# Reordered opening loads and an early activation-table load in the projection phase; the causal mask of the prompt's forgetting attention moved from score matmuls to a GPSIMD select on the exponentials

A Trainium2 kernel in raw Bass, reviewed for correctness before it was run.

## The reference

~~~python
import math
import jax, jax.numpy as jnp
from jax import lax
import numpy as np
D_MODEL = 1024
BATCH = 1
SEQ = 2048
DEPTH = 1
DEC_BATCH = 8
DEC_SEQ = 16
PAST_LEN = 1024
CHUNK = 64
Q_BLOCK = 128
HD = 64
FOX_HEADS = 8
FOX_WIDTH = FOX_HEADS * HD
DIFF_HEADS = 4
DIFF_WIDTH = DIFF_HEADS * 2 * HD
N_BUCKETS = 32
MAX_DISTANCE = 128
NORM_EPS = 1e-6
SCALE = HD ** -0.5
NEG_INF = -1e30
_SIZES = (FOX_WIDTH, FOX_WIDTH, FOX_WIDTH, FOX_WIDTH, FOX_HEADS,
          DIFF_WIDTH, DIFF_WIDTH, DIFF_WIDTH, DIFF_WIDTH, D_MODEL, D_MODEL)
IN_WIDTH = sum(_SIZES)
SPLIT_POINTS = tuple(sum(_SIZES[:i + 1]) for i in range(len(_SIZES) - 1))
kernel_name = "fox_diffattn_gated_hybrid_stream_step"
def rmsnorm(x, g):
    xf = x.astype(jnp.float32)
    y = xf * lax.rsqrt(jnp.mean(xf * xf, axis=-1, keepdims=True) + NORM_EPS) * g.astype(jnp.float32)
    return y.astype(x.dtype)
def t5_bucket(rel):
    nb = N_BUCKETS // 2
    side = jnp.where(rel > 0, nb, 0)
    n = jnp.abs(rel)
    max_exact = nb // 2
    large = max_exact + (jnp.log(jnp.maximum(n, 1).astype(jnp.float32) / max_exact)
                         / math.log(MAX_DISTANCE / max_exact) * (nb - max_exact)).astype(jnp.int32)
    large = jnp.minimum(large, nb - 1)
    return side + jnp.where(n < max_exact, n, large)
def sweep_queries(fn, qpos, *q_args):
    T = qpos.shape[0]
    if T <= Q_BLOCK or T % Q_BLOCK != 0:
        return fn(qpos, *q_args)
    nb = T // Q_BLOCK
    blk = lambda a: jnp.moveaxis(a.reshape(a.shape[0], nb, Q_BLOCK, *a.shape[2:]), 1, 0)
    out = lax.map(lambda args: fn(*args), (qpos.reshape(nb, Q_BLOCK),) + tuple(blk(a) for a in q_args))
    out = jnp.moveaxis(out, 0, 1)
    return out.reshape(out.shape[0], T, *out.shape[3:])
def _layer(x, past_fk, past_fv, past_fl, past_dk, past_dv, norm_g, w_in, b_f,
           lq1, lk1, lq2, lk2, subln_g, w_up_f, w_up_d, w_o, rel_bias, lambda_init):
    B, T, _ = x.shape
    P = past_fk.shape[1]
    dt = x.dtype
    f32 = jnp.float32
    h = rmsnorm(x, norm_g)
    proj = h @ w_in
    fq, fk, fv, fz, fl, dq, dk, dv, dz, ga, gb = jnp.split(proj, SPLIT_POINTS, axis=-1)
    fq = fq.reshape(B, T, FOX_HEADS, HD)
    fk = fk.reshape(B, T, FOX_HEADS, HD)
    fv = fv.reshape(B, T, FOX_HEADS, HD)
    logf = jax.nn.log_sigmoid((fl + b_f).astype(f32))
    dq = dq.reshape(B, T, DIFF_HEADS, 2, HD)
    dk = dk.reshape(B, T, DIFF_HEADS, 2, HD)
    dv = dv.reshape(B, T, DIFF_HEADS, 2 * HD)
    qpos = P + jnp.arange(T, dtype=jnp.int32)
    kpos = jnp.arange(P + T, dtype=jnp.int32)
    kf = jnp.concatenate([past_fk, fk], axis=1).astype(f32)
    vf = jnp.concatenate([past_fv, fv], axis=1).astype(f32)
    cum = lax.cumsum(jnp.concatenate([past_fl.astype(f32), logf], axis=1), axis=1)
    ck = jnp.swapaxes(cum, 1, 2)
    cq = cum[:, P:]
    def fox_block(qp, q, c):
        s = jnp.einsum('bqhd,bkhd->bhqk', q.astype(f32), kf) * SCALE
        s = s + jnp.swapaxes(c, 1, 2)[..., :, None] - ck[:, :, None, :]
        s = jnp.where(kpos[None, :] <= qp[:, None], s, NEG_INF)
        p = jax.nn.softmax(s, axis=-1)
        return jnp.einsum('bhqk,bkhd->bqhd', p, vf)
    of = sweep_queries(fox_block, qpos, fq, cq)
    kd = jnp.concatenate([past_dk, dk], axis=1).astype(f32)
    vd = jnp.concatenate([past_dv, dv], axis=1).astype(f32)
    lam = (jnp.exp(jnp.sum(lq1.astype(f32) * lk1.astype(f32)))
           - jnp.exp(jnp.sum(lq2.astype(f32) * lk2.astype(f32))) + lambda_init)
    table = rel_bias.astype(f32)
    def diff_block(qp, q):
        s = jnp.einsum('bqhmd,bkhmd->bhmqk', q.astype(f32), kd) * SCALE
        bias = table[t5_bucket(kpos[None, :] - qp[:, None])]
        s = s + jnp.transpose(bias, (2, 0, 1))[None, :, None]
        mask = (kpos[None, :] // CHUNK) <= (qp[:, None] // CHUNK)
        s = jnp.where(mask, s, NEG_INF)
        p = jax.nn.softmax(s, axis=-1)
        a = p[:, :, 0] - lam * p[:, :, 1]
        return jnp.einsum('bhqk,bkhe->bqhe', a, vd)
    od = sweep_queries(diff_block, qpos, dq)
    od = rmsnorm(od, subln_g) * (1.0 - lambda_init)
    yf = of.reshape(B, T, FOX_WIDTH).astype(dt) * jax.nn.silu(fz)
    yd = od.reshape(B, T, DIFF_WIDTH).astype(dt) * jax.nn.silu(dz)
    merged = jax.nn.sigmoid(ga) * (yf @ w_up_f) + jax.nn.sigmoid(gb) * (yd @ w_up_d)
    out = x + merged @ w_o
    return out, (fk, fv, logf.astype(dt), dk, dv)
def setup_inputs(seed: int = 0) -> dict:
    key = jax.random.key(seed)
    ks = jax.random.split(key, 24)
    nrm = lambda k, shape, s=1.0: jax.random.normal(k, shape, jnp.float32) * s
    return {
        "x_prompt": nrm(ks[0], (BATCH, SEQ, D_MODEL)),
        "x_sample": nrm(ks[1], (DEC_BATCH, DEC_SEQ, D_MODEL)),
        "cache_fox_k": nrm(ks[2], (DEPTH, DEC_BATCH, PAST_LEN, FOX_HEADS, HD)),
        "cache_fox_v": nrm(ks[3], (DEPTH, DEC_BATCH, PAST_LEN, FOX_HEADS, HD)),
        "cache_fox_logf": jax.nn.log_sigmoid(3.0 + nrm(ks[4], (DEPTH, DEC_BATCH, PAST_LEN, FOX_HEADS))),
        "cache_diff_k": nrm(ks[5], (DEPTH, DEC_BATCH, PAST_LEN, DIFF_HEADS, 2, HD)),
        "cache_diff_v": nrm(ks[6], (DEPTH, DEC_BATCH, PAST_LEN, DIFF_HEADS, 2 * HD)),
        "norm_in_g": 1.0 + nrm(ks[7], (DEPTH, D_MODEL), 0.05),
        "w_in": nrm(ks[8], (DEPTH, D_MODEL, IN_WIDTH), D_MODEL ** -0.5),
        "b_forget": 3.0 + nrm(ks[9], (DEPTH, FOX_HEADS), 0.5),
        "lambda_q1": nrm(ks[10], (DEPTH, HD), 0.1),
        "lambda_k1": nrm(ks[11], (DEPTH, HD), 0.1),
        "lambda_q2": nrm(ks[12], (DEPTH, HD), 0.1),
        "lambda_k2": nrm(ks[13], (DEPTH, HD), 0.1),
        "subln_g": 1.0 + nrm(ks[14], (DEPTH, 2 * HD), 0.05),
        "w_up_fox": nrm(ks[15], (DEPTH, FOX_WIDTH, D_MODEL), FOX_WIDTH ** -0.5),
        "w_up_diff": nrm(ks[16], (DEPTH, DIFF_WIDTH, D_MODEL), DIFF_WIDTH ** -0.5),
        "w_o": nrm(ks[17], (DEPTH, D_MODEL, D_MODEL), D_MODEL ** -0.5),
        "rel_bias": nrm(ks[18], (N_BUCKETS, DIFF_HEADS), 0.5),
        "final_norm_g": 1.0 + nrm(ks[19], (D_MODEL,), 0.05),
    }
def reference(x_prompt, x_sample, cache_fox_k, cache_fox_v, cache_fox_logf, cache_diff_k, cache_diff_v,
              norm_in_g, w_in, b_forget, lambda_q1, lambda_k1, lambda_q2, lambda_k2, subln_g,
              w_up_fox, w_up_diff, w_o, rel_bias, final_norm_g):
    hp, hs = x_prompt, x_sample
    Bp = x_prompt.shape[0]
    dt = x_prompt.dtype
    new_p, new_s = [], []
    for l in range(DEPTH):
        lambda_init = 0.8 - 0.6 * math.exp(-0.3 * l)
        w = (norm_in_g[l], w_in[l], b_forget[l], lambda_q1[l], lambda_k1[l], lambda_q2[l], lambda_k2[l],
             subln_g[l], w_up_fox[l], w_up_diff[l], w_o[l], rel_bias, lambda_init)
        hp, st_p = _layer(hp,
                          jnp.zeros((Bp, 0, FOX_HEADS, HD), dt), jnp.zeros((Bp, 0, FOX_HEADS, HD), dt),
                          jnp.zeros((Bp, 0, FOX_HEADS), dt),
                          jnp.zeros((Bp, 0, DIFF_HEADS, 2, HD), dt), jnp.zeros((Bp, 0, DIFF_HEADS, 2 * HD), dt),
                          *w)
        hs, st_s = _layer(hs, cache_fox_k[l], cache_fox_v[l], cache_fox_logf[l], cache_diff_k[l], cache_diff_v[l], *w)
        new_p.append(st_p)
        new_s.append(st_s)
    y_prompt = rmsnorm(hp, final_norm_g)
    y_sample = rmsnorm(hs, final_norm_g)
    stk = lambda states, i: jnp.stack([s[i] for s in states], axis=0)
    fox_k_p, fox_v_p, fox_logf_p, diff_k_p, diff_v_p = (stk(new_p, 0), stk(new_p, 1), stk(new_p, 2), stk(new_p, 3), stk(new_p, 4))
    fox_k_s, fox_v_s, fox_logf_s, diff_k_s, diff_v_s = (stk(new_s, 0), stk(new_s, 1), stk(new_s, 2), stk(new_s, 3), stk(new_s, 4))
    return (y_prompt, y_sample, fox_k_p, fox_v_p, fox_logf_p, diff_k_p, diff_v_p,
            fox_k_s, fox_v_s, fox_logf_s, diff_k_s, diff_v_s)
_drawn_inputs = setup_inputs
def setup_inputs(seed=0):
    import zlib
    import numpy as np
    out = dict(_drawn_inputs(seed))
    spreads = {}
    factors = {'cache_fox_logf': 4.818, 'lambda_q1': 8.0, 'lambda_q2': 3.144, 'subln_g': 4.587}
    for name, (base, spread) in spreads.items():
        noise = np.random.default_rng([zlib.crc32(name.encode()), seed]).standard_normal(out[name].shape)
        drawn = base * np.exp(spread * noise) if base else spread * noise
        out[name] = __import__('jax').numpy.asarray(drawn.astype(out[name].dtype))
    for name, factor in factors.items():
        out[name] = (out[name] * factor).astype(out[name].dtype)
    return out
~~~

## The kernel before

This version passed the check below.

Parts that the change does not touch are left out, as marked.

~~~python
import collections
import itertools
import math
from contextlib import ExitStack
import numpy as np
import concourse.bass as bass
from concourse import mybir
F32 = mybir.dt.float32
F32R = mybir.dt.float32r
BF16 = mybir.dt.bfloat16
ALU = mybir.AluOpType
ACT = mybir.ActivationFunctionType
AX = mybir.AxisListType
D_MODEL, SEQ, DEC_BATCH, DEC_SEQ, PAST = 1024, 2048, 8, 16, 1024
HD, FOX_HEADS, DIFF_HEADS = 64, 8, 4
WIDTH = 512
N_BUCKETS, MAX_DISTANCE = 32, 128
EPS = 1e-6
NEG = -1e30
LAMBDA_INIT = 0.8 - 0.6 * math.exp(-0.3 * 0)
P = 128
TOKENS = SEQ + DEC_BATCH * DEC_SEQ
TILES = TOKENS // P
PROMPT_TILES = SEQ // P
DK = D_MODEL // P
COL = dict(fq=0, fk=512, fv=1024, fz=1536, fl=2048, dq=2056, dk=2568, dv=3080, dz=3592, ga=4104, gb=5128)
# ... lines 27 to 30 left out
class Scope:
    def __init__(self, nc, ctx, prefix, keep):
        self.nc, self.ctx, self.prefix, self.keep = nc, ctx, prefix, keep
    def sb(self, name, shape, dt=F32):
        return self.ctx.enter_context(self.nc.sbuf_tensor(self.prefix + name, shape, dt))
    def ps(self, name, shape, dt=F32):
        return self.ctx.enter_context(self.nc.psum_tensor(self.prefix + name, shape, dt))
    def sem(self, name):
        sem = self.nc.alloc_semaphore(name=self.prefix + name)
        self.keep.append(sem)
        return sem
PASSES = [[(0, 512), (512, 512)], [(0, 384), (384, 384), (768, 384)]]
PASS_COLS = [1024, 1152]
PASS_PROMPT = [7, 9]
PAIRS = [(0, 4), (1, 5, 2, 6, 3, 7)]
def qkv(kinds, fts):
    return [(kind, COL[("d" if ft >= 4 else "f") + kind] + ft % 4 * P, ft) for ft in fts for kind in kinds]
COLUMNS = [("f", COL["fl"], 0)] + qkv("qkv", PAIRS[0])
# ... lines 49 to 51 left out
NT = len(COLUMNS)
NG = 2 * NT
def project(nc, d, keep, link):
    s = Scope(nc, None, "p_", keep)
    KT, KEYS, SEQS = KEY_TILES_S, PAST + DEC_SEQ, 4
# ... lines 57 to 88 left out
    with ExitStack() as space:
# ... lines 90 to 104 left out
        with ExitStack() as first:
            t_ = Scope(nc, first, "t_", keep)
            BH = DEC_BATCH * FOX_HEADS
# ... lines 108 to 111 left out
            cumS = t_.sb("cumS", [BH, PAST + DEC_SEQ])
            rb = t_.sb("rb", [N_BUCKETS, DIFF_HEADS])
            rbw = t_.sb("rbw", [N_BUCKETS, DIFF_HEADS, P])
            hot = t_.sb("hot", [N_BUCKETS, 2, REL])
            wide = t_.sb("wide", [P, 2, DIFF_HEADS, REL])
            band = t_.sb("band", [P, 2, DIFF_HEADS, BAND])
# ... lines 118 to 124 left out
    yield
    const_in, eps_set = s.sem("const_in"), s.sem("eps_set")
    x_in = [s.sem(f"x_in{i}") for i in range(3)]
    squared, rooted, inverted, scaled = (s.sem(n) for n in ("squared", "rooted", "inverted", "scaled"))
# ... lines 129 to 136 left out
    f_act, f_dve, lf_out, lf_stored = s.sem("f_act"), s.sem("f_dve"), s.sem("lf_out"), s.sem("lf_stored")
    past_in, past_turned, line_made, new_in, nckS_stored = (s.sem(n) for n in (
        "past_in", "past_turned", "line_made", "new_in", "nckS_stored"))
    bucket_in, rbw_made, wide_ready, wide_taken, wide_out, band_in, band_step, band_stored = (s.sem(n) for n in (
        "bucket_in", "rbw_made", "wide_ready", "wide_taken", "wide_out", "band_in", "band_step", "band_stored"))
    lfT_in, cum_step, nck_stored = s.sem("lfT_in"), s.sem("cum_step"), s.sem("nck_stored")
    k_in = [s.sem(f"k_in{b}") for b in range(SEQS)]
    small_in, v_in, sel_in, set_made = s.sem("small_in"), s.sem("v_in"), s.sem("sel_in"), s.sem("set_made")
    scored, added, maxed, weighed = (s.sem(n) for n in ("scored", "added", "maxed", "weighed"))
    v_inverted, v_summed, rows_made, merged, o_made, o_stored = (s.sem(n) for n in (
        "v_inverted", "v_summed", "rows_made", "merged", "o_made", "o_stored"))
    finished = s.sem("finished")
    kind_of = lambda g: COLUMNS[g % NT][0]
    pass_of = lambda g: g // NT
    chunks = lambda g: PASSES[pass_of(g)]
    tiles_of = lambda p: PASS_COLS[p] // P
    evictor = lambda g: "act" if kind_of(g) in "qzg" else "dve"
    groups = lambda g: [(t0, min(4, tiles_of(pass_of(g)) - t0)) for t0 in range(0, tiles_of(pass_of(g)), 4)]
    def events():
        out = [("X", 0), ("LW", 0), ("X", 1), ("X", 2), ("LW", 1), ("N", 0), ("W", 0), ("N", 1)]
        def head(t):
            return [("H", t, 0), ("H", t, 1)]
        for t in range(4):
            if t + 3 < 8:
                out.append(("X", t + 3))
            out += [("N", t + 2)] if t + 2 < 8 else []
            out += head(t)
            if t == 1:
                out.append(("W", 1))
        out += [("M", 0, 0), ("X", 7), ("N", 6)] + head(4) + [("V", 0, 0), ("M", 1, 0), ("N", 7)] + head(5) + [("V", 1, 0)]
        out += head(6) + head(7) + [("M", 0, 1), ("V", 0, 1), ("LW", 2), ("M", 1, 1), ("V", 1, 1), ("W", 2), ("LW", 3), ("R", 1), ("S", 1)]
        side = collections.defaultdict(list)
        def at(g, c, *items):
            side[g, c].extend(items)
        at(2, 0, ("F", 0, 0), ("B0",))
        for i in range(8):
            at(2 + i // 2, i % 2, ("B1", i))
        at(2, 1, ("F", 0, 1))
        at(3, 0, ("F", 0, 2))
        at(4, 0, ("F", 0, 3))
# ... lines 177 to 191 left out
        at(NT + 10, 0, ("C3",))
        slot = lambda n: (NT + n // 3, n % 3)
        for n in range(UNITS):
            s0 = FIRST_SLOT + STRIDE * n
# ... lines 196 to 228 left out
    UNITS, FIRST_SLOT, STRIDE = 16, 4, 7
    EVENTS = events()
# ... lines 231 to 258 left out
    for g in rows_at:
        rows_before[g] = max([rows_at[o] for o in rows_at if o < g] + [0])
    last_chunk = lambda g: (g, len(chunks(g)) - 1)
    OP = 1152
    PASS0 = max(acc_at[a] for a in acc_at if a[0] < NT) + 1
    S_SMALL, S_V = 16 * 11, 16 * 5
# ... lines 265 to 271 left out
    def x_rows(t):
        if t == 7:
            return d["x_sample"].rearrange("b t m -> (b t) m")
        tile = t if t < 7 else t - 1
        return d["x_prompt"][0, tile * P:(tile + 1) * P, :]
    def h_cols(t):
        p = t // 8 if t < 8 else 1
        at = t if p == 0 else t - 8
        return p, slice(at * P, (at + 1) * P)
    def prompt_cols(p):
        return slice(0, 7 * P) if p == 0 else slice(7 * P, SEQ)
    def sync(sp):
        sp.dma_start(ident[:], d["ident"]).then_inc(const_in, 16)
        sp.dma_start(bias, d["b_forget"].rearrange("a h -> h a")).then_inc(const_in, 16)
        for ev_ in EVENTS:
            what = ev_[0]
            if what == "X":
                t = ev_[1]
                if t >= 3:
                    sp.wait_ge(scaled, t - 2)
                sp.dma_start(x[:, t % 3, :], x_rows(t)).then_inc(x_in[t % 3], 16)
                if t == 0:
                    sp.dma_start(gain[:], d["norm_in_g"].to_broadcast([P, D_MODEL])).then_inc(const_in, 16)
            elif what == "LW":
                g = ev_[1]
                if g >= 2:
                    sp.wait_ge(lo_made, g - 1)
                col = COLUMNS[g % NT][1]
                sp.dma_start(raw[:, g % 2], d["w_in"][0, :, col:col + P].rearrange("(k p) n -> p k n", p=P)).then_inc(w_in_[g % 2], 16)
                if g == 1:
                    sp.dma_start(rb[:], d["rel_bias"]).then_inc(bucket_in, 16)
                    sp.dma_start(hot[:], d["buckets"]).then_inc(bucket_in, 16)
                    for b in range(DEC_BATCH):
                        sp.dma_start(past[:, :, b, :], d["cache_fox_logf"][0, b].rearrange("(t p) h -> p t h", p=P)).then_inc(past_in, 16)
            elif what == "S":
                g = ev_[1]
                kind, p, ft = kind_of(g), pass_of(g), COLUMNS[g % NT][2]
                n_p = PASS_PROMPT[p] * P
                if kind in "zg":
                    sp.wait_ge(taken["act"], taken_at[last_chunk(g)])
                    dst = d[kind + "T"]
                    sp.dma_start(dst[ft, :, prompt_cols(p)], ev[:, g % 2, 0:n_p]).then_inc(stored[g % 2], 16)
                    if p == 0:
                        sp.dma_start(dst[ft, :, SEQ:TOKENS], ev[:, g % 2, n_p:n_p + P]).then_inc(stored[g % 2], 16)
                elif kind in "qk":
                    sp.wait_ge(taken[evictor(g)], taken_at[last_chunk(g)])
# ... lines 318 to 461 left out
    def evict(eng, g, c):
# ... lines 463 to 480 left out
        elif kind == "f":
            last = nc.vector.tensor_scalar(fl[pass_of(g)][:, at:at + n], src[0:FOX_HEADS], bias, None, ALU.add)
        else:
            last = nc.vector.tensor_copy(dst, src)
        last.then_inc(taken[evictor(g)], 1)
    def gpsimd(pool):
        for ev_ in EVENTS:
            if ev_[0] == "R":
# ... lines 489 to 493 left out
                    pool.wait_ge(split_stored, 32 * (n - 1))
                src = ev[:, g % 2, 0:n_p]
                nc.gpsimd.tensor_scalar(ev_hi[:, 0:n_p], src, 1.0, 1.0, ALU.mult, ALU.mult).then_inc(split_hi_made, 1)
                pool.wait_ge(split_hi_made, n)
                nc.gpsimd.tensor_tensor(ev_lo[:, 0:n_p], src, ev_hi[:, 0:n_p].bitcast(F32), ALU.subtract).then_inc(split_lo_made, 1)
                pool.wait_ge(split_lo_made, n)
            elif ev_[0] == "ATT":
                if ev_[1] == ("I", 0):
                    quiet(pool)
                link["attention"]["gpsimd"](pool, [ev_[1]])
        pool.wait_ge(finished, 1)
    def scalar(act):
        act.wait_ge(eps_set, 2)
        for ev_ in EVENTS:
            what = ev_[0]
            if what == "W":
                g = ev_[1]
                act.wait_ge(w_in_[g % 2], 16 * (g // 2 + 1))
                if g >= 2:
                    act.wait_ge(summed, acc_at[last_chunk(g - 2)] + 1)
                nc.scalar.copy(w_hi[g % 2][:], raw[:, g % 2]).then_inc(hi_made, 1)
            elif what == "N":
                t = ev_[1]
                act.wait_ge(x_in[t % 3], 16 * (t // 3 + 1))
                if t >= 2:
# ... lines 519 to 521 left out
                act.wait_ge(squared, t + 1)
                nc.scalar.activation(root[:, t:t + 1], ms[:, t:t + 1], ACT.Sqrt, bias=eps).then_inc(rooted, 1)
            elif what == "H":
                t, half = ev_[1:]
# ... lines 526 to 556 left out
            elif what == "Q":
                n = ev_[1]
                act.wait_ge(maxed, n + 1)
                if n:
                    act.wait_ge(turned, turn_at["E", n - 1, 2] + 1)
                    act.wait_ge(v_inverted, n)
                nc.scalar.activation(e_s[:], tab[:, 0:KEYS], ACT.Exp, bias=s_stat[:, 0:1], accum_out=s_stat[:, 1:2]).then_inc(weighed, 1)
            elif what == "C1":
                act.wait_ge(past_turned, 2)
                nc.scalar.copy(line[:, 0:PAST], tab[0:BH, 0:PAST]).then_inc(line_made, 1)
    def vector(dve):
        nc.vector.memset(eps, EPS).then_inc(eps_set, 1)
        nc.vector.memset(one, 1.0).then_inc(eps_set, 1)
        dve.wait_ge(const_in, 48)
        for ev_ in EVENTS:
            what = ev_[0]
# ... lines 573 to 628 left out
            elif what == "B0":
                dve.wait_ge(bucket_in, 32)
                nc.vector.tensor_copy(rbw[:], rb[:].rearrange("b (h a) -> b h a", a=1)
                                      .to_broadcast([N_BUCKETS, DIFF_HEADS, P])).then_inc(rbw_made, 1)
# ... lines 633 to 636 left out
            elif what == "C1":
                dve.wait_ge(line_made, 1)
                dve.wait_ge(new_in, 16 * DEC_BATCH)
                nc.vector.tensor_copy(cumS[:, 0:1], line[:, 0:1]).then_inc(line_made, 1)
                dve.wait_ge(line_made, 2)
                nc.vector.tensor_tensor_scan(cumS[:], one[0:BH].to_broadcast([BH, PAST + DEC_SEQ]), line[:], 0.0,
                                             ALU.mult, ALU.subtract).then_inc(line_made, 2)
            elif what == "B3":
                i = ev_[1]
                if i == 0:
                    dve.wait_ge(band_in, 16 * 2 * DIFF_HEADS)
                    nc.vector.memset(band[0:HD, 0, :, BAND - HD:BAND], NEG)
                    nc.vector.memset(band[HD:P, 1, :, 0:HD], NEG).then_inc(band_step, 1)
                    dve.wait_ge(band_step, 1)
                    nc.vector.tensor_copy(part[0][:], band[:]).then_inc(band_step, 1)
# ... lines 652 to 689 left out
            elif what == "Q":
# ... lines 691 to 693 left out
                if not diff:
                    tail = add[:, PAST:KEYS]
                    nc.vector.tensor_tensor(tail, tail, causal, ALU.add).then_inc(added, 1)
                    dve.wait_ge(added, 2 * n + 1)
                dve.wait_ge(scored, n + 1)
# ... lines 699 to 736 left out
    def tensor(pe):
        pe.wait_ge(const_in, 48)
        def turn_slot(ev_):
            n = turn_at[ev_]
# ... lines 741 to 743 left out
        for ev_ in EVENTS:
# ... lines 745 to 847 left out
            elif what == "B1":
# ... lines 849 to 851 left out
                else:
                    pe.wait_ge(wide_taken, i)
                nc.tensor.matmul(tab[:, 1024:1024 + REL], rbw[:, i % 4, :], hot[:, i // 4, :], start=True, stop=True).then_inc(wide_ready, 1)
            elif what == "C0":
                half = ev_[1]
                pe.wait_ge(past_in, 16 * DEC_BATCH)
                for t in range(4 * half, 4 * half + 4):
                    last = nc.tensor.transpose(tab[0:BH, t * P:(t + 1) * P], past[:, t, :, :].rearrange("p b h -> p (b h)"), ident[:])
# ... lines 860 to 863 left out
MERGE_N = 384
MERGE_EVEN = 5
MERGE_LAST = TOKENS - MERGE_EVEN * MERGE_N
N_DIFF = 4
STAGED = 8
def merge(nc, d, keep, link):
    s = Scope(nc, None, "e_", keep)
    N = MERGE_N
    HALF = D_MODEL // 2
# ... lines 873 to 880 left out
    with ExitStack() as space:
# ... lines 882 to 899 left out
        U = [[s.ps(f"U{i}{j}", [P, 512]) for j in range(2)] for i in range(2)]
# ... lines 901 to 917 left out
    CH = MERGE_EVEN + 1
# ... lines 919 to 921 left out
    ROWS = [(c, tt) for c in range(CH) for tt in range(rows_of(c))]
    row_at = {r: n for n, r in enumerate(ROWS)}
    WEIGHTS = [(h, k) for h in range(2) for k in range(DK)]
    NW = len(WEIGHTS)
    NH = NW // 2
# ... lines 927 to 1006 left out
    EARLY = early()
    EVENTS = events()
    Y_KIND = [("d", 0), ("d", 1), ("f", 0), ("f", 1), ("d", 2), ("f", 2), ("d", 3), ("f", 3)]
# ... lines 1010 to 1031 left out
    def sync(sp, events):
        att = link["attention"]
        for ev_ in events:
            what = ev_[0]
            if what == "I":
                sp.dma_start(gcol, d["subln_g"].rearrange("a p -> p a")).then_inc(const_in, 16)
                att["pair_done"](sp)
            elif what == "LW":
# ... lines 1040 to 1070 left out
            elif what == "LG":
# ... lines 1072 to 1076 left out
                for side in range(2):
                    sp.dma_start(pair[:, dt % 2, side, 0:width(c)], d["gT"][side * DK + dt, :, tokens(c)]).then_inc(pair_in[dt % 2], 16)
    def gpsimd(pool, events):
        for ev_ in events:
            if ev_[0] == "I":
                nc.gpsimd.memset(eps, EPS).then_inc(const_set, 1)
                nc.gpsimd.memset(ones[:], 1.0 / P).then_inc(const_set, 1)
                pool.dma_start(gain[:], d["final_norm_g"].rearrange("(a n) -> a n", a=1).to_broadcast([P, D_MODEL])).then_inc(gain_in, 16)
            elif ev_[0] == "W":
                n = ev_[1]
                if n < NH:
                    pool.wait_ge(raw_in[n % STAGED], 16)
                    nc.gpsimd.tensor_scalar(up_part(up_hi, n), staged(n), 1.0, 1.0, ALU.mult, ALU.mult).then_inc(up_hi_pool, 1)
                    pool.wait_ge(up_hi_pool, n + 1)
                else:
# ... lines 1092 to 1110 left out
    def scalar(act, events):
        for ev_ in events:
# ... lines 1113 to 1133 left out
            elif what == "MN":
# ... lines 1135 to 1137 left out
                act.wait_ge(mean_made, g + 1)
                nc.scalar.activation(bank, bank, ACT.Ln, bias=eps).then_inc(logged, 1)
                act.wait_ge(logged, g + 1)
                nc.scalar.activation(bank, bank, ACT.Exp, scale=-0.5).then_inc(rooted, 1)
# ... lines 1142 to 1169 left out
    def vector(dve, events):
        for ev_ in events:
            what = ev_[0]
            if what == "SQ" and ev_[1:] == (0, 0):
                dve.wait_ge(const_in, 16)
                nc.vector.tensor_scalar(gcol, gcol, 1.0 - LAMBDA_INIT, None, ALU.mult).then_inc(gcol_set, 1)
                dve.wait_ge(gcol_set, 1)
# ... lines 1177 to 1251 left out
    def tensor(pe, events):
        for ev_ in events:
# ... lines 1254 to 1286 left out
            elif what == "O":
# ... lines 1288 to 1303 left out
                last.then_inc(o_done, 1)
    link["merge"] = dict(early=EARLY, sync=sync, gpsimd=gpsimd, scalar=scalar, vector=vector, tensor=tensor)
    yield dict(rest=EVENTS, finish=finish)
KEY_TILES_S = PAST // P
BAND = 2 * P
REL = 3 * P
# ... lines 1310 to 1321 left out
QUERIES = 4 * P
BLOCKS = SEQ // QUERIES
CHUNK_KEYS = 1024
def prompt_attention(nc, d, keep, link):
    s = Scope(nc, None, "a_", keep)
    MAPS = 2
    FT = 8
    pair_of = lambda f: f // 2 + 4 * (f % 2)
    ROW_C = HD + 2
    E_SLOTS, W_SLOTS = 6, 3
    with ExitStack() as space:
        s.ctx = space
        maps = [[[s.sb(f"{n}_0{m}", [P, SEQ], F32R) for m in range(MAPS)] for n in ("q1", "k1", "q2", "k2")]]
    yield
    with ExitStack() as space:
        s.ctx = space
        with ExitStack() as small:
            s.ctx = small
            with ExitStack() as early:
                lam_prod = Scope(nc, early, "a_", keep).sb("lam_prod", [P, 2, HD])
            nmax, total = s.sb("nmax", [P, 2, 2, 8]), s.sb("total", [P, 2, 2, 8])
            nm, gap, log_sum, const = (s.sb(n, [P, 2, 8]) for n in ("nm", "gap", "log_sum", "const"))
            scaled_sum = s.sb("scaled_sum", [P, 2, 8])
            c_hi, c_lo = s.sb("c_hi", [8, P], F32R), s.sb("c_lo", [8, P], F32R)
            ident, ident16 = s.sb("ident", [P, P]), s.sb("ident16", [P, P], BF16)
            lam_in, lam = s.sb("lam_in", [P, 4, HD]), s.sb("lam", [P, 8])
            causal = s.sb("causal", [P, 2, P], BF16)
            v = [s.sb("v0", [P, PROMPT_TILES, P])]
            link["v0"] = v[0]
        s.ctx = space
        s.sb("space", [P, 6 * D_MODEL])
        maps.append([[s.sb(f"{n}_1{m}", [P, SEQ], F32R) for m in range(MAPS)] for n in ("q1", "k1", "q2", "k2")])
        q1, k1, q2, k2 = ([maps[f][n] for f in range(2)] for n in range(4))
        e = s.sb("e", [P, E_SLOTS, MAPS, QUERIES])
        w = s.sb("w", [P, W_SLOTS, QUERIES])
        o = s.sb("o", [P, 2, QUERIES])
        v.append(s.sb("v1", [P, PROMPT_TILES, P]))
        band = s.sb("band", [P, 2, 3, BAND], BF16)
        sa = [s.ps(f"sa{i}", [P, CHUNK_KEYS]) for i in range(2)]
        cT = s.ps("cT", [P, 512])
        op = s.ps("op", [P, QUERIES])
        sb_ = [s.ps(f"sb{m}", [P, QUERIES]) for m in range(MAPS)]
    yield
    maps_in = [[s.sem(f"maps_in{f}{m}") for m in range(MAPS)] for f in range(2)]
    side_in, v_in = ([s.sem(f"{n}{f}") for f in range(2)] for n in ("side_in", "v_in"))
    const_in, const_set = s.sem("const_in"), s.sem("const_set")
    ones_set, causal_set = [s.sem(f"ones_set{f}") for f in range(2)], s.sem("causal_set")
    a_scored, a_maxed, a_summed = s.sem("a_scored"), s.sem("a_maxed"), s.sem("a_summed")
    f_dve, f_act, c_turned = s.sem("f_dve"), s.sem("f_act"), s.sem("c_turned")
    c_in = [s.sem(f"c_in{i}") for i in range(2)]
    b_scored, e_made, w_made, multiplied = (s.sem(n) for n in ("b_scored", "e_made", "w_made", "multiplied"))
    o_made = s.sem("o_made")
    stored = [s.sem(f"stored{i}") for i in range(2)]
    NB = FT * BLOCKS
    A_UNITS = []
    B_UNITS = []
    for b in range(NB):
        Q = b % BLOCKS
        for t in range(4):
            for m in range(MAPS):
                for c in range(1 + Q // 2):
                    A_UNITS.append((b, m, t, c))
        B_UNITS += [(b, kt) for kt in range(4 * Q + 4)]
    NA, NU = len(A_UNITS), len(B_UNITS)
    NUF = NU // FT
    is_diff = lambda b: b // BLOCKS % 2 == 1
    n_diff = list(itertools.accumulate([0] + [is_diff(b) for b, kt in B_UNITS]))
    a_width = lambda a: min(CHUNK_KEYS, (4 * (a[0] % BLOCKS) + a[2] + 1) * P - CHUNK_KEYS * a[3])
    a_first = {b: min(i for i, a in enumerate(A_UNITS) if a[0] == b) for b in range(NB)}
    a_last = {b: max(i for i, a in enumerate(A_UNITS) if a[0] == b) for b in range(NB)}
    b_first = {b: min(i for i, u in enumerate(B_UNITS) if u[0] == b) for b in range(NB)}
    b_last = {b: max(i for i, u in enumerate(B_UNITS) if u[0] == b) for b in range(NB)}
    two = lambda b: b % BLOCKS >= 2
    dve_at, act_at = {}, {}
    for b in range(NB):
        for step in (["min", "gap", "scale", "add"] if two(b) else []) + ["const", "hi", "lo"]:
            dve_at[b, step] = len(dve_at) + 1
        for step in (["exp"] if two(b) else []) + ["ln"]:
            act_at[b, step] = len(act_at) + 1
    def side_total(f):
        return 16 * (6 if f % 2 else 2) * (f // 2 + 1)
    LEAD = 9
    STEP = 300
    a_work = list(itertools.accumulate([0] + [a_width(unit) + STEP for unit in A_UNITS]))
    RATE = 1.04 * a_work[NA] / NU
    FINISH = ["X", 0, 1, 2, None, None, 3, 4]
    def events():
        head = [[] for _ in range(HEAD_FIRST + HEAD_SLOTS)]
        head[0] += [("I", 0)]
        for n in range(6 * MAPS):
            head[1 + n] += [("LM", 0, n // 6, n % 6)]
        head[4] += [("LS", 0)]
        head[6 * MAPS - 1] += [("I", 2)]
        head[6 * MAPS + 1] += [("LV", 0)]
        head[HEAD_FIRST] += [("I", 3)]
        out, finish = [], []
# ... lines 1418 to 1481 left out
    HEAD_FIRST, HEAD_SLOTS = 15, 12
    HEAD, EVENTS = events()
    def valid(u):
        b, kt = B_UNITS[u]
        return slice(max(0, kt - 4 * (b % BLOCKS)) * P, QUERIES)
# ... lines 1487 to 1495 left out
    def sync(sp, events):
# ... lines 1497 to 1520 left out
        def load(f):
            load_side(f)
            for m in range(MAPS):
                for n in range(6):
                    load_map(f, m, n)
            load_v(f)
        for ev in events:
            if ev == ("I", 0):
                sp.dma_start(ident[:], d["ident"]).then_inc(const_in, 16)
                for n, name in enumerate(("lambda_q1", "lambda_k1", "lambda_q2", "lambda_k2")):
                    sp.dma_start(lam_in[:, n, :], d[name].to_broadcast([P, HD])).then_inc(const_in, 16)
            elif ev[0] == "MERGE":
                link["merge"]["sync"](sp, [ev[1]])
# ... lines 1534 to 1545 left out
            elif ev[0] == "O":
                b = ev[1]
                f, Q = b // BLOCKS, b % BLOCKS
                sp.wait_ge(o_made, b + 1)
                sp.dma_start(d["oT"][pair_of(f), :, Q * QUERIES:(Q + 1) * QUERIES], o[:, b % 2, :]).then_inc(stored[b % 2], 16)
    def gpsimd(pool, events):
        for ev in events:
            if ev == ("I", 0):
                for m in range(MAPS):
                    nc.gpsimd.memset(k2[0][m][HD:HD + 4, :].bitcast(F32), 1.0).then_inc(ones_set[0], 1)
                    nc.gpsimd.memset(q2[0][m][HD:HD + 4, :].bitcast(F32), 1.0).then_inc(ones_set[0], 1)
                pool.wait_ge(ones_set[0], 4)
                nc.gpsimd.memset(causal[:], 0.0).then_inc(causal_set, 1)
                pool.wait_ge(causal_set, 1)
                nc.gpsimd.affine_select(out=causal[:, 0], in_=causal[:, 0], compare_op=ALU.is_ge, fill=NEG, base=0,
                                        pattern=[[-1, P]], channel_multiplier=1).then_inc(causal_set, 1)
                nc.gpsimd.affine_select(out=causal[:, 1], in_=causal[:, 1], compare_op=ALU.is_ge, fill=NEG, base=0,
                                        pattern=[[1, P]], channel_multiplier=-1).then_inc(causal_set, 1)
            elif ev == ("I", 1):
                for m in range(MAPS):
                    nc.gpsimd.memset(k2[1][m][HD:HD + 4, :].bitcast(F32), 1.0).then_inc(ones_set[1], 1)
                    nc.gpsimd.memset(q2[1][m][HD:HD + 4, :].bitcast(F32), 1.0).then_inc(ones_set[1], 1)
                pool.wait_ge(ones_set[1], 4)
                for m in range(MAPS):
                    nc.gpsimd.memset(k2[1][m][HD:HD + 2, :].bitcast(F32), 0.0).then_inc(ones_set[1], 1)
            elif ev[0] == "MERGE":
                link["merge"]["gpsimd"](pool, [ev[1]])
            elif ev[0] == "F" and ev[2] == 4:
                b = ev[1]
                f, Q = b // BLOCKS, b % BLOCKS
                pool.wait_ge(f_dve, dve_at[b, "lo"])
                for m in range(MAPS):
                    for r, part in enumerate((c_hi, c_lo)):
                        pool.dma_start(q2[f % 2][m][ROW_C + r:ROW_C + r + 1, Q * QUERIES:(Q + 1) * QUERIES].bitcast(F32),
                                     part[4 * m:4 * m + 4, :].bitcast(F32)).then_inc(c_in[b % 2], 16)
    def scalar(act, events):
        for ev in events:
            if ev == ("I", 1):
                nc.scalar.preload_act_table_set("natural_log_exp_and_others")
            elif ev[0] == "MERGE":
                link["merge"]["scalar"](act, [ev[1]])
            elif ev == ("I", 2):
                act.wait_ge(const_in, 16 * 5)
                nc.scalar.copy(ident16[:], ident[:]).then_inc(const_set, 1)
                act.wait_ge(const_set, 3)
                nc.scalar.activation(lam[:, 2:3], lam[:, 0:1], ACT.Exp).then_inc(const_set, 1)
                nc.scalar.activation(lam[:, 3:4], lam[:, 1:2], ACT.Exp).then_inc(const_set, 1)
            elif ev[0] == "X":
# ... lines 1594 to 1597 left out
                col = 4 * m + t
                nc.scalar.activation(scores_of(ev[1]), scores_of(ev[1]), ACT.Exp, bias=nmax[:, b % 2, c, col:col + 1],
                                     accum_out=total[:, b % 2, c, col:col + 1]).then_inc(a_summed, 1)
            elif ev[0] == "F":
# ... lines 1602 to 1615 left out
            elif ev[0] == "E":
                u = ev[1]
                cols = valid(u)
                for m in range(MAPS):
                    act.wait_ge(b_scored, 2 * u + m + 1)
                    if m == 0 and u >= E_SLOTS:
                        if is_diff(B_UNITS[u - E_SLOTS][0]):
                            act.wait_ge(w_made, n_diff[u - E_SLOTS + 1])
                        else:
                            act.wait_ge(multiplied, u - E_SLOTS + 1)
                    nc.scalar.activation(e[:, u % E_SLOTS, m, cols], sb_[m][:, cols], ACT.Exp).then_inc(e_made, 1)
    def vector(dve, events):
        for ev in events:
            if ev == ("I", 2):
                dve.wait_ge(const_in, 16 * 5)
                for n in range(2):
                    nc.vector.tensor_tensor_reduce(out=lam_prod[:, n, :], in0=lam_in[:, 2 * n, :], in1=lam_in[:, 2 * n + 1, :],
# ... lines 1633 to 1675 left out
            elif ev[0] == "W" and is_diff(B_UNITS[ev[1]][0]):
                u = ev[1]
                cols = valid(u)
                dve.wait_ge(e_made, 2 * u + 2)
                dve.wait_ge(multiplied, u - W_SLOTS + 1)
                nc.vector.scalar_tensor_tensor(w[:, u % W_SLOTS, cols], e[:, u % E_SLOTS, 1, cols], lam[:, 5:6],
                                               e[:, u % E_SLOTS, 0, cols], ALU.mult, ALU.add).then_inc(w_made, 1)
            elif ev[0] == "O":
                b = ev[1]
# ... lines 1685 to 1688 left out
    def tensor(pe, events):
        def scores_a(a):
# ... lines 1691 to 1702 left out
            for half, (b0, n_b) in enumerate(banks(a_width(A_UNITS[a]))):
# ... lines 1704 to 1707 left out
                for kt in range(tile + 1):
                    at = kt * P - k0
                    if is_diff(b) and tile - 1 <= kt <= tile and 0 <= at < n_b:
                        if kt == tile and kt * P > k0:
                            continue
                        n_m = 2 * P if kt < tile and at + 2 * P <= n_b else P
                        c0 = (kt - tile + 1) * P
                        adds += [(slice(at, at + n_m), band[:, 0, n, c0:c0 + n_m]) for n in range(3)]
                    elif not is_diff(b) and kt == tile and 0 <= at < n_b:
                        adds.append((slice(at, at + P), causal[:, 0]))
                nc.tensor.matmul(out, q1[z][m][:, qs], k1[z][m][:, k0:k0 + wide], start=True, stop=False)
                for cols, msk in adds:
                    nc.tensor.matmul(out[:, cols], ident16[:], msk, start=False, stop=False)
                last = nc.tensor.matmul(out, q2[z][m][0:ROW_C, qs], k2[z][m][0:ROW_C, k0:k0 + wide], start=False, stop=True)
            last.then_inc(a_scored, 1)
        def scores_b(u):
            b, kt = B_UNITS[u]
            f, Q = b // BLOCKS, b % BLOCKS
            z = f % 2
            if u == b_first[b]:
# ... lines 1728 to 1731 left out
            for m in range(MAPS):
                if u:
                    pe.wait_ge(e_made, 2 * u + m - 1)
                out = sb_[m][:, c0:QUERIES]
                qs = slice(Q * QUERIES + c0, (Q + 1) * QUERIES)
                nc.tensor.matmul(out, k1[z][m][:, ks], q1[z][m][:, qs], start=True, stop=False)
                if is_diff(b) and kt >= 4 * Q - 1:
                    t0 = kt - 4 * Q
                    lo, hi = max(t0, 0) * P, min(t0 + 2, 4) * P
                    for n in range(3):
                        nc.tensor.matmul(sb_[m][:, lo:hi], ident16[:], band[:, 1, n, lo - t0 * P:hi - t0 * P],
                                         start=False, stop=False)
                elif not is_diff(b) and kt >= 4 * Q:
                    nc.tensor.matmul(sb_[m][:, r * P:(r + 1) * P], ident16[:], causal[:, 1], start=False, stop=False)
                nc.tensor.matmul(out, k2[z][m][0:ROW_C + 2, ks], q2[z][m][0:ROW_C + 2, qs], start=False,
                                 stop=True).then_inc(b_scored, 1)
        def product(u):
            b, kt = B_UNITS[u]
            z, Q = b // BLOCKS % 2, b % BLOCKS
            if is_diff(b):
                pe.wait_ge(w_made, n_diff[u + 1])
            else:
                pe.wait_ge(e_made, 2 * u + 2)
            if kt == 0 and b % BLOCKS == 0:
                pe.wait_ge(v_in[z], 16 * (b // BLOCKS // 2 + 1))
            if kt == 0 and b:
                pe.wait_ge(o_made, b)
            final = kt - 4 * Q == 3
            cols = valid(u)
            if is_diff(b):
                last = nc.tensor.matmul(op[:, cols], v[z][:, kt, :], w[:, u % W_SLOTS, cols], start=(kt == 0), stop=final)
            else:
                for m in range(MAPS):
                    last = nc.tensor.matmul(op[m * HD:(m + 1) * HD, cols], v[z][:, kt, m * HD:(m + 1) * HD],
                                            e[:, u % E_SLOTS, m, cols], start=(kt == 0), stop=final)
            last.then_inc(multiplied, 1)
        for ev in events:
            if ev == ("I", 3):
                pe.wait_ge(ones_set[0], 4)
                pe.wait_ge(const_in, 16 * 5)
                pe.wait_ge(const_set, 7)
                pe.wait_ge(causal_set, 3)
            elif ev[0] == "MERGE":
                link["merge"]["tensor"](pe, [ev[1]])
            elif ev[0] == "A":
                scores_a(ev[1])
            elif ev[0] == "B":
                scores_b(ev[1])
            elif ev[0] == "V":
                product(ev[1])
            elif ev[0] == "F" and ev[2] == 3:
                b = ev[1]
                pe.wait_ge(f_dve, dve_at[b, "const"])
                nc.tensor.transpose(cT[0:8, 0:P], const[:, 0, :], ident[:]).then_inc(c_turned, 1)
    def finish(sp):
        for n in range(2):
# ... lines 1788 to 1791 left out
    def first_stored(sp):
        sp.wait_ge(stored[0], 16 * ((NB - BLOCKS) // 2 + 1))
    def scores_free(pe):
        pe.wait_ge(a_summed, NA)
# ... lines 1796 to 1801 left out
    link["attention"] = dict(pair_done=pair_done, first_stored=first_stored, scores_free=scores_free, done=done,
                             head=HEAD, sync=sync, gpsimd=gpsimd, scalar=scalar, vector=vector, tensor=tensor)
    yield dict(rest=EVENTS, finish=finish)
def sample_rows():
    out = np.zeros((P, 3 * HD + 1 + DEC_SEQ), np.float32)
    for r in range(P):
# ... lines 1808 to 1810 left out
        out[r, 3 * HD] = m
        out[r, 3 * HD + 2 + t:] = NEG
    return out
SCRATCH = dict(q_hi=(8, P, SEQ), q_lo=(8, P, SEQ), k_hi=(8, P, SEQ), k_lo=(8, P, SEQ),
# ... lines 1815 to 1818 left out
INPUTS = ["x_prompt", "x_sample", "cache_fox_k", "cache_fox_v", "cache_fox_logf", "cache_diff_k", "cache_diff_v",
          "norm_in_g", "w_in", "b_forget", "lambda_q1", "lambda_k1", "lambda_q2", "lambda_k2", "subln_g",
          "w_up_fox", "w_up_diff", "w_o", "rel_bias", "final_norm_g"]
OUTPUTS = [("y_prompt", (SEQ, D_MODEL), (1, SEQ, D_MODEL)), ("y_sample", (P, D_MODEL), (DEC_BATCH, DEC_SEQ, D_MODEL))]
# ... lines 1823 to 1828 left out
def attend(nc, d, keep):
    link = {}
    with ExitStack() as ctx:
# ... lines 1832 to 1834 left out
        ctx.enter_context(nc.sbuf_tensor("shared", [P, 16 * D_MODEL], F32))
# ... lines 1836 to 1873 left out
def kernel(**inputs):
# ... lines 1875 to 1881 left out
    d = {name[3:]: nc.dram_tensor(name, a.shape, mybir.dt.from_np(a.dtype), kind="ExternalInput").ap()
         for name, a in arrays.items()}
    for name, shape, _ in OUTPUTS:
        d[name] = nc.dram_tensor(f"out_{name}", shape, F32, kind="ExternalOutput").ap()
    for name, shape in SCRATCH.items():
        d[name] = nc.dram_tensor(f"scratch_{name}", shape, F32, kind="Internal").ap()
    d["band"] = nc.dram_tensor("scratch_band", (2, DIFF_HEADS, 3, P, BAND), BF16, kind="Internal").ap()
# ... lines 1889 to 1892 left out
~~~

## The change

The opening loads are reordered so that the first token tiles reach the chip sooner. The identity and bias loads move behind token tile 0, the bucket and cached log-forget loads move behind `X 7`, and the square-root activation table is loaded before the first use. In the second pass of prompt attention, the TensorE matmul that added the causal mask to each diagonal tile is dropped. GPSIMD instead zeroes the future keys in each diagonal square of `e` after the exponential, and the product waits on a new semaphore, `e_masked`.

~~~diff
--- before.py
+++ after.py
@@ -152,16 +152,18 @@
     tiles_of = lambda p: PASS_COLS[p] // P
     evictor = lambda g: "act" if kind_of(g) in "qzg" else "dve"
     groups = lambda g: [(t0, min(4, tiles_of(pass_of(g)) - t0)) for t0 in range(0, tiles_of(pass_of(g)), 4)]
     def events():
-        out = [("X", 0), ("LW", 0), ("X", 1), ("X", 2), ("LW", 1), ("N", 0), ("W", 0), ("N", 1)]
+        out = [("X", 0), ("X", 1), ("LW", 0), ("X", 2), ("N", 0), ("W", 0), ("N", 1)]
         def head(t):
             return [("H", t, 0), ("H", t, 1)]
         for t in range(4):
             if t + 3 < 8:
                 out.append(("X", t + 3))
             out += [("N", t + 2)] if t + 2 < 8 else []
             out += head(t)
+            if t == 0:
+                out.append(("LW", 1))
             if t == 1:
                 out.append(("W", 1))
         out += [("M", 0, 0), ("X", 7), ("N", 6)] + head(4) + [("V", 0, 0), ("M", 1, 0), ("N", 7)] + head(5) + [("V", 1, 0)]
         out += head(6) + head(7) + [("M", 0, 1), ("V", 0, 1), ("LW", 2), ("M", 1, 1), ("V", 1, 1), ("W", 2), ("LW", 3), ("R", 1), ("S", 1)]
@@ -280,10 +282,8 @@
         return p, slice(at * P, (at + 1) * P)
     def prompt_cols(p):
         return slice(0, 7 * P) if p == 0 else slice(7 * P, SEQ)
     def sync(sp):
-        sp.dma_start(ident[:], d["ident"]).then_inc(const_in, 16)
-        sp.dma_start(bias, d["b_forget"].rearrange("a h -> h a")).then_inc(const_in, 16)
         for ev_ in EVENTS:
             what = ev_[0]
             if what == "X":
                 t = ev_[1]
@@ -291,19 +291,21 @@
                     sp.wait_ge(scaled, t - 2)
                 sp.dma_start(x[:, t % 3, :], x_rows(t)).then_inc(x_in[t % 3], 16)
                 if t == 0:
                     sp.dma_start(gain[:], d["norm_in_g"].to_broadcast([P, D_MODEL])).then_inc(const_in, 16)
+                    sp.dma_start(ident[:], d["ident"]).then_inc(const_in, 16)
+                    sp.dma_start(bias, d["b_forget"].rearrange("a h -> h a")).then_inc(const_in, 16)
+                elif t == 7:
+                    sp.dma_start(rb[:], d["rel_bias"]).then_inc(bucket_in, 16)
+                    sp.dma_start(hot[:], d["buckets"]).then_inc(bucket_in, 16)
+                    for b in range(DEC_BATCH):
+                        sp.dma_start(past[:, :, b, :], d["cache_fox_logf"][0, b].rearrange("(t p) h -> p t h", p=P)).then_inc(past_in, 16)
             elif what == "LW":
                 g = ev_[1]
                 if g >= 2:
                     sp.wait_ge(lo_made, g - 1)
                 col = COLUMNS[g % NT][1]
                 sp.dma_start(raw[:, g % 2], d["w_in"][0, :, col:col + P].rearrange("(k p) n -> p k n", p=P)).then_inc(w_in_[g % 2], 16)
-                if g == 1:
-                    sp.dma_start(rb[:], d["rel_bias"]).then_inc(bucket_in, 16)
-                    sp.dma_start(hot[:], d["buckets"]).then_inc(bucket_in, 16)
-                    for b in range(DEC_BATCH):
-                        sp.dma_start(past[:, :, b, :], d["cache_fox_logf"][0, b].rearrange("(t p) h -> p t h", p=P)).then_inc(past_in, 16)
             elif what == "S":
                 g = ev_[1]
                 kind, p, ft = kind_of(g), pass_of(g), COLUMNS[g % NT][2]
                 n_p = PASS_PROMPT[p] * P
@@ -502,8 +504,9 @@
                     quiet(pool)
                 link["attention"]["gpsimd"](pool, [ev_[1]])
         pool.wait_ge(finished, 1)
     def scalar(act):
+        nc.scalar.preload_act_table_set("sqrt_and_friends")
         act.wait_ge(eps_set, 2)
         for ev_ in EVENTS:
             what = ev_[0]
             if what == "W":
@@ -1344,9 +1347,9 @@
             scaled_sum = s.sb("scaled_sum", [P, 2, 8])
             c_hi, c_lo = s.sb("c_hi", [8, P], F32R), s.sb("c_lo", [8, P], F32R)
             ident, ident16 = s.sb("ident", [P, P]), s.sb("ident16", [P, P], BF16)
             lam_in, lam = s.sb("lam_in", [P, 4, HD]), s.sb("lam", [P, 8])
-            causal = s.sb("causal", [P, 2, P], BF16)
+            causal = s.sb("causal", [P, 1, P], BF16)
             v = [s.sb("v0", [P, PROMPT_TILES, P])]
             link["v0"] = v[0]
         s.ctx = space
         s.sb("space", [P, 6 * D_MODEL])
@@ -1369,8 +1372,9 @@
     a_scored, a_maxed, a_summed = s.sem("a_scored"), s.sem("a_maxed"), s.sem("a_summed")
     f_dve, f_act, c_turned = s.sem("f_dve"), s.sem("f_act"), s.sem("c_turned")
     c_in = [s.sem(f"c_in{i}") for i in range(2)]
     b_scored, e_made, w_made, multiplied = (s.sem(n) for n in ("b_scored", "e_made", "w_made", "multiplied"))
+    e_masked = s.sem("e_masked")
     o_made = s.sem("o_made")
     stored = [s.sem(f"stored{i}") for i in range(2)]
     NB = FT * BLOCKS
     A_UNITS = []
@@ -1384,8 +1388,10 @@
         B_UNITS += [(b, kt) for kt in range(4 * Q + 4)]
     NA, NU = len(A_UNITS), len(B_UNITS)
     NUF = NU // FT
     is_diff = lambda b: b // BLOCKS % 2 == 1
+    on_edge = lambda b, kt: not is_diff(b) and kt >= 4 * (b % BLOCKS)
+    n_edge = list(itertools.accumulate([0] + [on_edge(b, kt) for b, kt in B_UNITS]))
     n_diff = list(itertools.accumulate([0] + [is_diff(b) for b, kt in B_UNITS]))
     a_width = lambda a: min(CHUNK_KEYS, (4 * (a[0] % BLOCKS) + a[2] + 1) * P - CHUNK_KEYS * a[3])
     a_first = {b: min(i for i, a in enumerate(A_UNITS) if a[0] == b) for b in range(NB)}
     a_last = {b: max(i for i, a in enumerate(A_UNITS) if a[0] == b) for b in range(NB)}
@@ -1558,10 +1564,8 @@
                 nc.gpsimd.memset(causal[:], 0.0).then_inc(causal_set, 1)
                 pool.wait_ge(causal_set, 1)
                 nc.gpsimd.affine_select(out=causal[:, 0], in_=causal[:, 0], compare_op=ALU.is_ge, fill=NEG, base=0,
                                         pattern=[[-1, P]], channel_multiplier=1).then_inc(causal_set, 1)
-                nc.gpsimd.affine_select(out=causal[:, 1], in_=causal[:, 1], compare_op=ALU.is_ge, fill=NEG, base=0,
-                                        pattern=[[1, P]], channel_multiplier=-1).then_inc(causal_set, 1)
             elif ev == ("I", 1):
                 for m in range(MAPS):
                     nc.gpsimd.memset(k2[1][m][HD:HD + 4, :].bitcast(F32), 1.0).then_inc(ones_set[1], 1)
                     nc.gpsimd.memset(q2[1][m][HD:HD + 4, :].bitcast(F32), 1.0).then_inc(ones_set[1], 1)
@@ -1569,8 +1573,15 @@
                 for m in range(MAPS):
                     nc.gpsimd.memset(k2[1][m][HD:HD + 2, :].bitcast(F32), 0.0).then_inc(ones_set[1], 1)
             elif ev[0] == "MERGE":
                 link["merge"]["gpsimd"](pool, [ev[1]])
+            elif ev[0] == "E" and on_edge(*B_UNITS[ev[1]]):
+                u = ev[1]
+                pool.wait_ge(e_made, 2 * u + 2)
+                at = valid(u).start
+                square = e[:, u % E_SLOTS, :, at:at + P]
+                nc.gpsimd.affine_select(out=square, in_=square, compare_op=ALU.is_ge, fill=0.0, base=0,
+                                        pattern=[[0, MAPS], [1, P]], channel_multiplier=-1).then_inc(e_masked, 1)
             elif ev[0] == "F" and ev[2] == 4:
                 b = ev[1]
                 f, Q = b // BLOCKS, b % BLOCKS
                 pool.wait_ge(f_dve, dve_at[b, "lo"])
@@ -1740,10 +1751,8 @@
                     lo, hi = max(t0, 0) * P, min(t0 + 2, 4) * P
                     for n in range(3):
                         nc.tensor.matmul(sb_[m][:, lo:hi], ident16[:], band[:, 1, n, lo - t0 * P:hi - t0 * P],
                                          start=False, stop=False)
-                elif not is_diff(b) and kt >= 4 * Q:
-                    nc.tensor.matmul(sb_[m][:, r * P:(r + 1) * P], ident16[:], causal[:, 1], start=False, stop=False)
                 nc.tensor.matmul(out, k2[z][m][0:ROW_C + 2, ks], q2[z][m][0:ROW_C + 2, qs], start=False,
                                  stop=True).then_inc(b_scored, 1)
         def product(u):
             b, kt = B_UNITS[u]
@@ -1751,8 +1760,10 @@
             if is_diff(b):
                 pe.wait_ge(w_made, n_diff[u + 1])
             else:
                 pe.wait_ge(e_made, 2 * u + 2)
+                if on_edge(b, kt):
+                    pe.wait_ge(e_masked, n_edge[u + 1])
             if kt == 0 and b % BLOCKS == 0:
                 pe.wait_ge(v_in[z], 16 * (b // BLOCKS // 2 + 1))
             if kt == 0 and b:
                 pe.wait_ge(o_made, b)
@@ -1769,9 +1780,9 @@
             if ev == ("I", 3):
                 pe.wait_ge(ones_set[0], 4)
                 pe.wait_ge(const_in, 16 * 5)
                 pe.wait_ge(const_set, 7)
-                pe.wait_ge(causal_set, 3)
+                pe.wait_ge(causal_set, 2)
             elif ev[0] == "MERGE":
                 link["merge"]["tensor"](pe, [ev[1]])
             elif ev[0] == "A":
                 scores_a(ev[1])
~~~

## The check

The check is the build for the chip, then a run in the instruction-level simulator with its race detector on. The run must end, and the outputs must be finite and agree with the reference within bounds. The ways it can end:

A. it passes
B. a data race: two accesses to the same memory (SBUF, PSUM or DRAM) that nothing orders, a PSUM bank conflict among them
C. a semaphore race: a wait that different increments can meet, or an increment or clear that is not ordered with a wait and can change what the wait sees
D. deadlock or hang: instructions wait on each other for ever, whether the build finds the cycle, the simulator stops, or the run times out
E. NaN or inf turns up in an output or on the way
F. wrong values: finite, but they differ from the reference by more than the check allows
G. a read of memory that was never written or still holds another tile's data, or an access out of bounds
H. the build refuses the kernel: no space, an operand or instruction that the hardware rules do not allow, or a check of the builder such as low-precision accumulation
I. the chip stops the program with an error

## The review, before the run

**Mask geometry.** Partitions of `e` are keys and columns are queries. `pattern=[[0, MAPS], [1, P]], channel_multiplier=-1` keeps column j of both maps where j - p >= 0. That is the condition of the removed `causal[:, 1]`. The square starts at `valid(u).start`, which is (kt - 4Q)·128 for edge units, at most 384, so `at + P` never passes 512. Columns to the right are wholly allowed. Columns to the left are outside `valid(u)` and are not read by the product.

**Order on `e`.**
- ACT writes both maps and increments `e_made` twice. Pool waits `e_made, 2 * u + 2`.
- PE waits `e_masked, n_edge[u + 1]`, which counts edges up to and including u. Pool is the only incrementer, and the total is 4 fox tiles × 4 blocks × 4 = 64.
- ACT reuses the slot six units later, after `multiplied, u - E_SLOTS + 1`. That product has itself waited for the mask, so the select cannot meet the next write.
- Diff units are not edges and keep their `w_made` route.

**Numerics.** Scores of future keys now pass through Exp unmasked. Their excess over the row's log-sum is the forget sum across at most 127 positions plus a query-key difference. With a forget bias near 3 the sum is about 10. With a bias near 2 it is about 25. Adding several units for the dot product leaves the exponent far below 88, where fp32 overflows. The enlarged `cache_fox_logf` affects only the sample path. The select writes exact zeros, and the log-sum still comes from the first pass, which uses `causal[:, 0]`.

**PSUM.** The group on `sb_[m]` still opens with `start=True` over all of `out` and closes with the `k2`/`q2` matmul. Removing a middle matmul leaves no column unwritten.

**Causal tile.** It has one memset and one select, hence `causal_set` reaches 2 and PE waits 2. The tile shrinks by 256 bytes per partition, so `v0` moves down into space the old tile held. The `small` group is about 12 KiB inside a 24 KiB reservation, so it still fits. The guard of the `v0` load is not shown.

**Deadlock.** Pool used to run ahead to `("F", b, 4)`; it now stops at edge units first. A cycle would need the `F` step of block b to be listed after an edge `E` unit of block b. The finish sequence has eight places and `LEAD` is 9, which points to the `F` step being listed first. The hidden event builder is the only open point. Pool's merge work could block only if it were listed before the last edge unit of tile 6. `pair_done` suggests that it belongs to tile 7, which is diff and has no edge.

**Opening loads.**
- `const_in` still totals 48, and DVE and PE wait for the full 48. All three loads are issued at `("X", 0)`, before sync's first wait.
- `LW 1` now follows `X 3`, which waits `scaled` 1. That needs only tile 0 and the constants. `W 1` is listed later.
- `bucket_in` (32) and `past_in` (128) keep their totals. They are issued at `X 7`, ahead of the group 2 side events such as `B0` and `B1`.
- `X 7` waits `scaled` 5, and the visible order puts no consumer of these loads before it.

**Table load.** `preload_act_table_set("sqrt_and_friends")` deserves the least trust. The Trainium skill's "ScalarE: Activation LUTs" page lists the set as `sqrt_and_others`, and the kernel's other preload uses the `_and_others` form. If the builder does not know the name, the build stops. The departure from both nearby spellings suggests that it was taken from the library's own list. A known set does no harm, since later functions get their own loads.

**Engine rules.** `e` and `v` are plain fp32, so no rounded-operand rule applies. The select touches SBUF only, as GPSIMD must. One extra semaphore is allocated.

Chances: A 0.77, B 0.03, C 0.01, D 0.05, E 0.01, F 0.02, G 0.01, H 0.09, I 0.01.

Forecast: A

## The result

The version failed with a data race.

~~~text
RaceCondition: Serialization hazard (Pool instruction with Q7 core 0 writing SBUF partitions 64-79 then Pool instruction with Q7 core 4 writing SBUF partitions 64-79): the earlier instruction is Pool instruction #89 and engine Pool is only synchronized with Pool instructions through #87 when the current instruction issues; two Q7 cores both reading, or both writing, the same 16 SBUF partitions at the same time can corrupt data and hang the Pool engine (seen on trn2 hardware). Make the Pool engine wait for the earlier instruction's completion before it issues the current one.
Earlier instruction:
I-1936 :  PL Memset out=[dt.float32@a_k2_11_set+131072:[[2048, 2], [1, 2048]]] mode=Const constant=0  update:S[a_ones_set1]++1
Current instruction:
I-1938 :  PL TensorScalarAffineSelect wait:S[a_e_made]>=2 out=[dt.float32@a_e_set:[[6144, 128], [512, 2], [1, 128]]] in=[R[Pool_zero], dt.float32@a_e_set:[[6144, 128], [512, 2], [1, 128]]] base=0 pattern=[[0, 2], [1, 128]] channel_multiplier=-1 compare_op=AluOpType.is_ge fill_value=nan  update:S[a_e_masked]++1
~~~

## The repair

A later version passed the same check. Against the failing version:

~~~diff
--- before.py
+++ after.py
@@ -1571,18 +1571,22 @@
                     nc.gpsimd.memset(q2[1][m][HD:HD + 4, :].bitcast(F32), 1.0).then_inc(ones_set[1], 1)
                 pool.wait_ge(ones_set[1], 4)
                 for m in range(MAPS):
                     nc.gpsimd.memset(k2[1][m][HD:HD + 2, :].bitcast(F32), 0.0).then_inc(ones_set[1], 1)
             elif ev[0] == "MERGE":
                 link["merge"]["gpsimd"](pool, [ev[1]])
             elif ev[0] == "E" and on_edge(*B_UNITS[ev[1]]):
                 u = ev[1]
                 pool.wait_ge(e_made, 2 * u + 2)
+                if n_edge[u]:
+                    pool.wait_ge(e_masked, n_edge[u])
+                else:
+                    pool.wait_ge(ones_set[1], 6)
                 at = valid(u).start
                 square = e[:, u % E_SLOTS, :, at:at + P]
                 nc.gpsimd.affine_select(out=square, in_=square, compare_op=ALU.is_ge, fill=0.0, base=0,
                                         pattern=[[0, MAPS], [1, P]], channel_multiplier=-1).then_inc(e_masked, 1)
             elif ev[0] == "F" and ev[2] == 4:
                 b = ev[1]
                 f, Q = b // BLOCKS, b % BLOCKS
                 pool.wait_ge(f_dve, dve_at[b, "lo"])
                 for m in range(MAPS):
~~~

## Why

**The two instructions.** The message names two Pool instructions that touch different tensors.

The earlier one is a memset of constant 0 on `a_k2_11_set`, two rows of 2048 elements, updating `a_ones_set1`. It matches the last statement of the `("I", 1)` branch, `nc.gpsimd.memset(k2[1][m][HD:HD + 2, :].bitcast(F32), 0.0).then_inc(ones_set[1], 1)`, at m = 1. `HD` is 64, so it writes partitions 64 and 65.

The current one is the new select on `e`, 128 partitions wide, with `wait:S[a_e_made]>=2`. The code waits `2 * u + 2`, so u = 0. That is B unit (0, 0), an edge unit, and so the first select on `e` that Pool runs.

**Why they conflict.** No byte is shared. The clash is over which Q7 core serves which partitions. The tool gives partitions 64-79 to core 0 in the two-row memset that starts at partition 64. It gives the same partitions to core 4 in the full-width select. Two cores may then write the same 16 partitions, because Pool's program order does not hold the second instruction back until the first completes.

**The count.** The `("I", 1)` branch issues four memsets of 1.0, waits `pool.wait_ge(ones_set[1], 4)`, then issues two memsets of 0.0 with no wait after them. If those six are Pool instructions #84 to #89, the wait covers through #87, which is the number in the message. #88 and #89 stay open, and #89 is the m = 1 memset.

The select's only wait is `pool.wait_ge(e_made, 2 * u + 2)`. Unit 0 belongs to tile 0, which uses `k2[0]` and `q2[0]`. Its exponentials therefore need nothing from `k2[1]`, and `e_made` carries no news of the two memsets.

In the version before, the shown attention code on Pool followed `("I", 1)` only with DMA starts and the merge calls. The change put a full-width compute instruction there.

**The repair.** For the first edge unit `n_edge[u]` is 0, so the new `else` branch runs `pool.wait_ge(ones_set[1], 6)`. The total is 4 + 2 = 6, so Pool waits until both zero memsets have completed. This is a cure: the wait is on the completion of the very instruction the message names.

The other branch, `pool.wait_ge(e_masked, n_edge[u])`, makes each later select wait for the one before it. Every select covers partitions 0-127 from the same start, so each core should keep its own 16 partitions. The reported condition does not call for this wait. The smaller repair, a single wait for 6 after the zero memsets, is not run.

**Unrelated lines.** The repair leaves alone the reordered loads, the `sqrt_and_friends` preload, the smaller `causal` tile and the dropped mask matmul, and the repaired version passes. The printed `fill_value=nan` is not the fault either, since `fill=0.0` is kept.

**Not settled.** The message does not say whether the memsets were in fact still running when the select issued. No run shows whether the select-to-select waits are needed.

## On a chip

The tool message says that two Q7 cores writing the same 16 partitions at once can corrupt data and hang the Pool engine, seen on trn2 hardware, so harm is possible whenever the memset is still in flight as the select starts. The Trainium skill's "GPSIMD Engine Reference" supports the missing order, since it says consecutive Pool instructions are no barrier between cores, though the case it measures is a stale read. That page gives partitions 64-79 to core 4, so the memset's use of core 0 rests on the tool message alone. Nothing shown tells whether the two would overlap in time here.

## The review in hindsight

The section "**Order on `e`**" paired Pool with ACT and PE and closed each pair correctly. It never paired the select with the Pool instructions before it. "The select touches SBUF only, as GPSIMD must" was its only engine-rule check of the select, and the order among Pool's own instructions was examined only for deadlock.

Two places in the printed code pointed at the fault, though the event order that puts `("I", 1)` before the first select is in lines left out. `("I", 1)` ends with two memsets on partitions 64-65 after its last wait, leaving `ones_set[1]` at 6 with only 4 awaited on Pool.

In `("I", 0)`, `pool.wait_ge(ones_set[0], 4)` stands between memsets of `k2`/`q2` rows from partition 64 and a full-width memset of `causal`. Those share no bytes, so no data dependence explains that wait. It is the same kind of order the new select needed.

Least trust went to the table name `sqrt_and_friends`, which the repaired version keeps and passes with. Case B was given 0.03.

## What to carry to other kernels

When a change adds a GPSIMD instruction, compare it with the earlier Pool instructions whose completion Pool has not waited for, even when they touch other tensors. A narrow Pool instruction that starts at a partition other than 0 and a full-width one can put different Q7 cores on the same 16 partitions, and where both read, or both write, those partitions they need a completion wait or an explicit drain between them. Count the increments against the highest value Pool has waited for: here 6 were issued and 4 were awaited.
